# A change to a kernel

A Trainium2 kernel in raw Bass. Each change is traced through the code before it is run; then its result is given, and at the end why.

## The inputs

From the reference program:

~~~python
D_MODEL = 1024
BATCH = 1
SEQ = 512
DEPTH = 1
DEC_BATCH = 8
DEC_SEQ = 4
PAST_LEN = 2048
PAGE_SIZE = 128
HEAD_DIM = 64
D_ATT = D_MODEL
N_ATT_HEADS = D_ATT // HEAD_DIM
D_SSM = D_MODEL
N_SSM_HEADS = D_SSM // HEAD_DIM
N_SSM_GROUPS = 2
D_STATE = 128
CONV_WIDTH = 4
CONV_DIM = D_SSM + 2 * N_SSM_GROUPS * D_STATE
SSD_CHUNK = 128
D_MIX = D_ATT + D_SSM
DILATED_CONFIGS = ((128, 1), (512, 4), (2048, 16))
MAX_WINDOW = 2048
ATT_BLOCK = 128
PEER_HEADS = 8
PEER_NKEYS = 128
PEER_EXPERTS = PEER_NKEYS * PEER_NKEYS
PEER_TOPK = 16
PEER_DKEY = 256
PEER_BLOCK = 128
LN_EPS = 1e-5
RMS_EPS = 1e-5
ALPHA = (2 * DEPTH) ** 0.25
BETA = (8 * DEPTH) ** -0.25
Q_OFF = 0
K_OFF = D_ATT
V_OFF = 2 * D_ATT
Z_OFF = 3 * D_ATT
XBC_OFF = Z_OFF + D_SSM
DT_OFF = XBC_OFF + CONV_DIM
N_IN = DT_OFF + N_SSM_HEADS
kernel_name = 'hybrid_ssd_dilated_peer_step'
~~~

The reference program's inputs, by name, type and shape:

~~~text
x_prompt: float32 [1, 512, 1024]
x_sample: float32 [8, 4, 1024]
cache_k: float32 [1, 8, 2048, 16, 64]
cache_v: float32 [1, 8, 2048, 16, 64]
state_conv: float32 [1, 8, 3, 1536]
state_ssm: float32 [1, 8, 16, 64, 128]
w_in: float32 [1, 1024, 5648]
conv_w: float32 [1, 1536, 4]
conv_b: float32 [1, 1536]
dt_bias: float32 [1, 16]
a_log: float32 [1, 16]
d_skip: float32 [1, 16]
ssm_norm_g: float32 [1, 1024]
w_out: float32 [1, 2048, 1024]
ln1_g: float32 [1, 1024]
ln1_b: float32 [1, 1024]
peer_wq: float32 [1, 1024, 2048]
peer_keys: float32 [1, 2, 128, 128]
peer_u: float32 [1, 16384, 1024]
peer_v: float32 [1, 16384, 1024]
ln2_g: float32 [1, 1024]
ln2_b: float32 [1, 1024]
~~~

## The kernel

This version passes the check below. Parts that the changes do not touch are left out, as marked.

~~~python
import math
from contextlib import ExitStack
import numpy as np
import concourse.bass as bass
from concourse import mybir
F32 = mybir.dt.float32
U32 = mybir.dt.uint32
F32R = mybir.dt.float32r
I32 = mybir.dt.int32
ALU = mybir.AluOpType
ACT = mybir.ActivationFunctionType
AX = mybir.AxisListType
P = 128
D = 1024
DC = D // P
# ... lines 16 to 20 left out
TILES = QT + 1
# ... lines 22 to 32 left out
PH, PK, TOPK = 8, 128, 16
# ... lines 34 to 37 left out
SLAB = 32
GRP = 4
DT = 3
DEN = DT * P
FOLD = P // NS
RING = 8
# ... lines 44 to 61 left out
def constants():
# ... lines 63 to 90 left out
    for name, a in cols.items():
        at[name] = (n, a.shape[1])
        parts.append(a)
# ... lines 94 to 99 left out
        self.sem, self.base, self.n = sem, 0, 0
# ... lines 101 to 112 left out
def layer(nc, t):
    ctx = ExitStack()
    with ctx:
        def sem(name):
            return ctx.enter_context(nc.semaphore(name))
        KW = 256
        overlays = []
        def overlay(at, *dims, kind=F32):
            n = len(overlays)
            with nc.sbuf_tensor(f"under{n}", [P, int(at * KW)], F32):
                with nc.sbuf_tensor(f"overlay{n}", [P, int(np.prod(dims))], kind) as tensor:
                    overlays.append((tensor, dims))
# ... lines 125 to 207 left out
        def copy_cache(sp, side, x):
            src, dst = (("cache_k", "o_ks"), ("cache_vall", "o_vsall"))[side]
            cutout = lambda ap, lo: ap.rearrange("b s d -> b (s d)")[:, bass.ds(x * CHUNK + lo, CHUNK)]\
# ... lines 211 to 215 left out
        def sp_project(sp):
# ... lines 217 to 221 left out
            with sp.Fori(0, BLOCKS // 4) as x:
# ... lines 223 to 232 left out
        def act_project(act):
# ... lines 234 to 242 left out
            with act.Fori(0, 4) as x:
# ... lines 244 to 246 left out
            with act.Fori(0, 4) as x:
# ... lines 248 to 251 left out
            with act.Fori(0, 3) as x:
                for s in range(4):
                    hi(x + 8, s, (rows_ready, x * 10 + (5 if s < 2 else 10)))
        def pool_project(pool):
# ... lines 256 to 262 left out
            with pool.Fori(0, BLOCKS // 4) as x:
                for s in range(4):
                    pool.wait_ge(w_hi, x * 4 + (s + 1))
                    pool.tensor_tensor(ws[1][:, s], wraw[:, s], ws[0][:, s].bitcast(F32), ALU.subtract).then_inc(w_lo, 1)
        def dve_split_x(dve):
            for c in range(DC):
                dve.wait_ge(x_hi, c + 1)
                dve.tensor_tensor(xs[1][:, c, 0:TOK], xraw[:, c], xs[0][:, c, 0:TOK].bitcast(F32), ALU.subtract).then_inc(x_lo, 1)
            dve.wait_ge(x_hi, DC + 1)
            dve.tensor_tensor(dtw[1], dtw_raw, dtw[0].bitcast(F32), ALU.subtract).then_inc(x_lo, 1)
        def pe_project(pe):
# ... lines 274 to 282 left out
            with pe.Fori(0, FT // 4) as x:
# ... lines 284 to 292 left out
            with pe.Fori(0, VG // 2) as x:
# ... lines 294 to 302 left out
        def dve_project(dve):
# ... lines 304 to 307 left out
            with dve.Fori(0, XF // 4) as x:
# ... lines 309 to 313 left out
            with dve.Fori(0, 4) as x:
# ... lines 315 to 320 left out
            with dve.Fori(0, VG // 2) as x:
# ... lines 322 to 325 left out
        after = {}
        def dve_dt(dve):
# ... lines 328 to 339 left out
            after["ratio"] = step(dve.tensor_scalar(ratio, tmpb, 1.0, 1e-30, ALU.subtract, ALU.max))
# ... lines 341 to 973 left out
        def dve_ssd_run(dve):
            dve.wait_ge(normg_in, 16)
            dve.wait_ge(consts_in, 96)
            def differ(i):
# ... lines 978 to 982 left out
                dve_ssd.count_done(i, "wdiff", dve.tensor_tensor(wend[0:r, i], bank[0:r, b0 + 3, H:2 * H], tmpa[0:r, i], ALU.subtract))
# ... lines 984 to 1108 left out
        def layer_norm(dve, n, i, dst, work, g, b, product, loaded):
# ... lines 1110 to 1125 left out
            step(dve.tensor_scalar(x, x, mv[0:r, s, 0:1], mv[0:r, s, 1:2], ALU.subtract, ALU.mult))
# ... lines 1127 to 1231 left out
                        mm = pe.matmul(bank[0:NS, 6 + half, :], const("fold"), fsb[:, half * 512:(half + 1) * 512], start=True, stop=True)
                    mm.then_inc(mixed, 1)
                mm = tile(3, c, use(32 + c))
                mm.then_inc(mixed, 1) if c == 15 else mm.then_inc(w_used, 1)
                if c == 7:
                    turn_h(pe, 2)
                if c == 13:
                    turn_h(pe, 3)
            turn_h(pe, 4)
        def turn_h(pe, n):
            i = ORDER[n]
            pe.wait_ge(ln_step.sem, lnm["out", n])
            if n:
                pe.wait_ge(h_lo, 2 * n)
            for c in range(DC):
                mm = pe.transpose(bank[:, 4 + c // 4, (c % 4) * P:(c % 4) * P + rows(i)], h1[0:rows(i), i, c * P:(c + 1) * P],
                                  ident[0:rows(i), 0:rows(i)])
                if c % 4 == 3:
                    mm.then_inc(h_turned, 1)
        def turned_h(i, k):
            return bank[:, 4 + k, :].rearrange("p (c n) -> p c n", n=P)[:, :, 0:rows(i)]
        def low_h(dve, n):
            i = ORDER[n]
            for k in range(2):
                dve.wait_ge(h_hi, 2 * n + k + 1)
                hi, lo = (x[:, 4 * k:4 * k + 4, i * P:i * P + rows(i)] for x in hh)
                dve.tensor_tensor(lo, turned_h(i, k), hi.bitcast(F32), ALU.subtract).then_inc(h_lo, 1)
        def dve_out(dve):
            dve.wait_ge(ln_in, 32)
            act_ssd.wait(dve, QT, "last_kept")
            for s in range(2):
                dve.wait_ge(hn_stored[s], 16 * (NB // 2))
            def norm(n):
                i = ORDER[n]
                def loaded():
                    dve.wait_ge(xres_in[n % 2], 16 * (n // 2 + 1))
                    dve.wait_ge(mixed, n + 1)
                    return xres[0:rows(i), n % 2]
                b0 = 6 if i == QT else 2 * (i % 2)
                layer_norm(dve, n, i, h1[0:rows(i), i], hpre, lng, lnb, bank[0:rows(i), b0:b0 + 2, :], loaded)
            norm(0)
            norm(1)
            low_h(dve, 0)
            low_h(dve, 1)
            norm(2)
            norm(3)
            low_h(dve, 2)
            low_h(dve, 3)
            norm(4)
            low_h(dve, 4)
        def act_out(act):
            for n, i in enumerate(ORDER):
                if n == 2:
                    act.wait_ge(w_used, 15 + 16)
                    act.copy(fsb.rearrange("p (b n) -> p b n", b=2), bank[:, 6:8, :]).then_inc(fold_in, 1)
                act_root(act, n, i)
                for k in range(2):
                    act.wait_ge(h_turned, 2 * n + k + 1)
                    act.copy(hh[0][:, 4 * k:4 * k + 4, i * P:i * P + rows(i)], turned_h(i, k)).then_inc(h_hi, 1)
            for g in range(1, FOLD):
                act.dma_start(h1[g * NS:(g + 1) * NS, QT], h1[0:NS, QT]).then_inc(h_folded, 16)
        h_folded = sem("h_folded")
        QF = 2 * PH
        qT, skT = cut(66, 2, TOK), cut(74, 2, P)
        uraw = [overlay(at, DC, P) for at in (75, 79, 159, 163)]
        us = overlay(84, 4, DC, P, kind=F32R), overlay(50, 4, DC, P, kind=F32R)
        u_in, u_hi, u_lo = [sem(f"u_in{s}") for s in range(4)], sem("u_hi"), sem("u_lo")
        sall = cut(10, TILES, QF, PK)
        skT_in = sem("skT_in")
        q_ready, q_kept, s_ready, s_kept = (sem(n) for n in ("q_ready", "q_kept", "s_ready", "s_kept"))
        sall_zeroed = sem("sall_zeroed")
        def sp_query(sp):
            sp.dma_start(skT, t["peer_keys"]).then_inc(skT_in, 16)
            for s in range(4):
                sp.dma_start(uraw[s], t["peer_wq"][s]).then_inc(u_in[s], 16)
            copy_cache(sp, 1, 4)
            with sp.Fori(1, QF // 4) as k:
                for s in range(4):
                    sp.wait_ge(u_lo, k * 4 + (s - 3))
                    sp.dma_start(uraw[s], t["peer_wq"][bass.ds(k * 4 + s, 1)].rearrange("f p c n -> p (f c) n")).then_inc(u_in[s], 16)
# ... lines 1312 to 1317 stand in the diff
            def lo(a, s):
                pool.wait_ge(u_hi, a + 1)
                pool.tensor_tensor(us[1][:, s], uraw[s], us[0][:, s].bitcast(F32), ALU.subtract).then_inc(u_lo, 1)
            with pool.Fori(0, (QF + 2 * AHEAD) // 4) as x:
                for s in range(4):
                    lo(x * 4 + s, s)
            pool.wait_ge(topk.sem, after["sparse"])
            def early_row(g):
                if g >= 4:
                    pool.wait_ge(erow_done, g - 3)
                pool.indirect_dma_start(ering[g % 4], None, t["peer_rows"], bass.IndirectOffsetOnAxis(ap=rows3[:, g:g + 1], axis=0))\
                    .then_inc(erow_in[g % 4], 16)
            for g in range(4):
                early_row(g)
            for n in range(DT * AHEAD):
                lo(QF + 2 * AHEAD + n, n % 4)
                if n >= 4 and n % 2 == 0 and n // 2 + 2 < EARLY_ROWS:
# ... lines 1335 to 1340 stand in the diff
            pe.wait_ge(ln_step.sem, lnm["out", QT])
            pe.sem_inc(s_ready, 2)
            def query(f, s):
                pe.wait_ge(u_lo, f + 1)
                pe.wait_ge(q_kept, f + 1)
                for half in range(2):
                    for c in range(DC):
                        mm = product(pe, bank[:, 2 * (s % 2) + half, 0:HALF], [w[:, s, c] for w in us],
                                     [h[:, c, half * HALF:(half + 1) * HALF] for h in hh], c == 0, c == DC - 1)
                mm.then_inc(q_ready, 1)
            def score(f, s):
                pe.wait_ge(q_kept, f + 3)
                pe.wait_ge(s_kept, f * 2 + 2)
                for i in range(TILES):
                    mm = pe.matmul(bank[0:rows(i), 4 + 2 * (s % 2) + i // QT, (i % QT) * P:(i % QT + 1) * P],
                                   qT[:, s % 2, i * P:i * P + rows(i)], skT[:, s % 2], start=True, stop=True)
                mm.then_inc(s_ready, 1)
            with pe.Fori(0, QF // 4) as k:
                for s in range(5):
                    if s < 4:
                        query(k * 4 + s, s)
                    if s:
                        score(k * 4 + (s - 1), s - 1)
        def act_query(act):
            act.sem_inc(q_kept, 2)
            act.wait_ge(mixed, TILES)
            for s in range(4):
                hi_of(act, s, 0)
            with act.Fori(0, QF // 4) as k:
                for s in range(4):
                    f = k * 4 + s
                    act.wait_ge(q_ready, f + 1)
                    act.wait_ge(s_ready, f + 1)
                    act.copy(qT[:, s % 2].rearrange("p (h n) -> p h n", h=2), bank[:, 2 * (s % 2):2 * (s % 2) + 2, 0:HALF]).then_inc(q_kept, 1)
                    hi_of(act, s, k + 1)
        def dve_query(dve):
            dve.sem_inc(s_kept, 4)
            dve.wait_ge(sall_zeroed, 1)
            with dve.Fori(0, QF // 4) as k:
                for s in range(4):
                    f = k * 4 + s
                    dve.wait_ge(s_ready, f + 3)
                    dve.tensor_copy(sall[:, 0:QT, bass.ds(f, 1)].rearrange("p i o n -> p i (o n)"),
                                    bank[:, 4 + 2 * (s % 2), :].rearrange("p (i n) -> p i n", n=P)).then_inc(s_kept, 1)
                    dve.tensor_copy(sall[0:NS, QT, bass.ds(f, 1)].rearrange("p o n -> p (o n)"), bank[0:NS, 5 + 2 * (s % 2), 0:P]).then_inc(s_kept, 1)
        K8 = 8
        sc, sv = cut(100, QF, PK), cut(108, QF, TOPK)
        su = cut(109, QF, TOPK).bitcast(U32)
        si = cut(110, QF, TOPK)
        FULL = TOPK // 2
        CAND = TOPK + (FULL - 1) * FULL + TOPK - FULL
        cand = cut(111, PH, CAND)
        cv, cu, ca = cut(119, PH, TOPK), cut(119.5, PH, TOPK).bitcast(U32), cut(120, PH, TOPK).bitcast(U32)
        caf = cut(120.5, 2, PH, TOPK)
        cb_ = cut(121.5, PH, TOPK).bitcast(U32)
        first_, last_, row_ = cut(114, PH, TOPK), cut(114.5, PH, TOPK), cut(115, PH, TOPK)
        hot = cut(122, PH, TOPK, TOPK)
        chosen = cut(130, 3, PH * TOPK)
        hsum, hrec = cut(131.5, PH), cut(131.6, PH)
        slotT = cut(133, 3, DEN)
        rows3, w3, gate3 = cut(138, SLOTS).bitcast(U32), cut(139, SLOTS), cut(138.5, SLOTS)
        rows4, gate4 = cut(140, SLOTS).bitcast(U32), cut(140.5, SLOTS)
        rowsS, gateS, wS = cut(139.5, SLOTS_S).bitcast(U32), cut(139.625, SLOTS_S), cut(139.75, SLOTS_S)
        PER_ROWS, APART = TOPK // 2, 14
        EARLY_ROWS = DT * PER_ROWS
        ering = [cut(34 + 4 * r, D) for r in range(4)]
        erow_in, erow_done, h_copied = [sem(f"erow_in{s}") for s in range(4)], sem("erow_done"), sem("h_copied")
        picked, gate_exp, ch_turned, ch_kept = sem("picked"), sem("gate_exp"), sem("ch_turned"), sem("ch_kept")
        topk = Steps(sem("topk"))
        PER_TILE = 1 + 5 * QF + 4 + 5 * PH + 11 + 2 * 3 + 3
        SPARSE_TILE = PER_TILE + 2
        cv2 = cut(132, PH, TOPK)
        def dve_topk(dve):
            step = topk
            dve.wait_ge(s_kept, 2 * QF + 4)
            NEGBIG = -3.0e38
            fences = []
            searched = [0]
            def between(row):
                searched[0] += 1
                if row and searched[0] % APART == 0 and searched[0] // APART <= PER_ROWS:
                    row(searched[0] // APART - 1)
            def fence():
                step.wait(dve)
                fences.append(0)
# ... lines 1426 to 1441 left out
            def tile(scores, exps, kept, row=None):
                searched[0] = 0
                step(dve.tensor_copy(sc, scores))
                step.wait(dve)
                top16(lambda f: sc[:, f], PK, lambda f, k: sv[:, f, K8 * k:K8 * k + K8], lambda f, k: su[:, f, K8 * k:K8 * k + K8], QF, row)
                step.wait(dve)
                step(dve.tensor_copy(si, su))
                v = sv.rearrange("p (h s) k -> p h s k", s=2)
                spread = lambda x, n: x.unsqueeze(3).to_broadcast([P, PH, x.shape[2], n])
                step(dve.tensor_tensor(cand[:, :, 0:TOPK], v[:, :, 0, 0:1].to_broadcast([P, PH, TOPK]), v[:, :, 1], ALU.add))
                step(dve.tensor_tensor(cand[:, :, TOPK:CAND - FULL].rearrange("p h (a b) -> p h a b", b=FULL), spread(v[:, :, 0, 1:FULL], FULL),
                                       v[:, :, 1, 0:FULL].unsqueeze(2).to_broadcast([P, PH, FULL - 1, FULL]), ALU.add))
                step(dve.tensor_tensor(cand[:, :, CAND - FULL:], v[:, :, 0, FULL:], v[:, :, 1, 0:1].to_broadcast([P, PH, FULL]), ALU.add))
                step.wait(dve)
                top16(lambda f: cand[:, f], CAND, lambda f, k: cv[:, f, K8 * k:K8 * k + K8],
                      lambda f, k: cu[:, f, K8 * k:K8 * k + K8], PH, row)
                step.wait(dve)
                step(dve.tensor_scalar(ca, cu, 3, None, ALU.logical_shift_right))
                step(dve.tensor_scalar(cb_, cu, 7, None, ALU.bitwise_and))
                step.wait(dve)
                step(dve.tensor_copy(caf[:, 0], ca))
                step(dve.tensor_copy(caf[:, 1], cb_))
                step.wait(dve)
                step(dve.scalar_tensor_tensor(last_, caf[:, 0], float(FULL + 1), caf[:, 1], ALU.is_equal, ALU.mult))
                step(dve.tensor_scalar(first_, caf[:, 0], 1.0, float(FULL), ALU.is_equal, ALU.mult))
                step(dve.tensor_scalar(row_, caf[:, 0], -1.0, 0.0, ALU.add, ALU.max))
                step.wait(dve)
                step(dve.tensor_tensor(caf[:, 0], row_, last_, ALU.add))
                step(dve.tensor_tensor(first_, first_, last_, ALU.subtract))
                step.wait(dve)
                step(dve.tensor_tensor(caf[:, 1], caf[:, 1], first_, ALU.add))
                step(dve.tensor_tensor(cv2, cv, cv[:, :, 0:1].to_broadcast([P, PH, TOPK]), ALU.subtract))
                shifted = step.n
                step.wait(dve)
                if kept is not None:
                    dve.wait_ge(ch_turned, kept)
                iv = si.rearrange("p (h s) k -> p h s k", s=2)
                for side in range(2):
                    step(dve.tensor_tensor(hot, caf[:, side].unsqueeze(3).to_broadcast([P, PH, TOPK, TOPK]),
                                           const("iota")[:, 0:TOPK].unsqueeze(1).unsqueeze(1).to_broadcast([P, PH, TOPK, TOPK]), ALU.is_equal))
                    step.wait(dve)
                    step(dve.tensor_tensor(hot, hot, iv[:, :, side].unsqueeze(2).to_broadcast([P, PH, TOPK, TOPK]), ALU.mult))
                    step.wait(dve)
                    step(dve.tensor_reduce(chosen[:, side].rearrange("p (h k) -> p h k", k=TOPK), hot, AX.X, ALU.add))
                    step.wait(dve)
                dve.wait_ge(gate_exp, exps)
                step(dve.tensor_reduce(hsum, cv2, AX.X, ALU.add))
                step.wait(dve)
                step(dve.reciprocal(hrec, hsum))
                step.wait(dve)
                step(dve.tensor_tensor(chosen[:, 2].rearrange("p (h k) -> p h k", k=TOPK), cv2,
                                       hrec.unsqueeze(2).to_broadcast([P, PH, TOPK]), ALU.mult))
                step.wait(dve)
                return shifted
            for s, (i, r, to, gates) in enumerate(((DT, P, rows3, gate3), (QT, NS, rows4, gate4))):
                shifted = tile(sall[:, i], s + 1, None)
                if s == 0:
                    after["shifted_sparse"] = shifted
                step(dve.scalar_tensor_tensor(to[0:r], chosen[0:r, 0], float(PK), chosen[0:r, 1], ALU.mult, ALU.add))
                step(dve.tensor_copy(gates[0:r], chosen[0:r, 2]))
                step.wait(dve)
            after["sparse"] = step.base + step.n
            dve.wait_ge(h_copied, 1)
            with dve.Fori(0, DT) as i:
                step.enter(i, PER_TILE)
                def early_dot(r):
                    at = ering[r % 4].rearrange("p (b n) -> p b n", b=2)
                    dve.wait_ge(erow_in[r % 4], i * (16 * PER_ROWS // 4) + 16 * (r // 4 + 1))
                    dve.scalar_tensor_tensor(at, at, 1.0, bank[:, 4:6, :], ALU.mult, ALU.mult, accum_out=w3[:, bass.ds(i * PER_ROWS + r, 1)]).then_inc(erow_done, 1)
                after["shifted"] = step.outer + tile(sall[:, bass.ds(i, 1)].rearrange("p o f n -> p (o f) n"), i + 3, i + 1, early_dot)
            step.leave(DT)
            after["topk"] = after["sparse"] + DT * PER_TILE
        AHEAD = 16
        EARLY, SLABS = AHEAD * TILES, DEN // SLAB
        UPS = 3
        TAIL = EARLY + SLABS * UPS
        ORDER_IN_SLAB = (("u", 0, 0), 0, ("u", 0, 1), 1, 2, ("u", 1, 0), 3, ("u", 1, 1), 4, 5, ("u", 2, 0), 6, ("u", 2, 1), 7)
        LEAD, KEEP_LAG = 2, 3
        slab = [cut(10, PK, SLAB), cut(26, PK, SLAB)]
        aring = cut(66, 4, DEN)
        hot_a, hot_b = cut(100, 2, 4, P), cut(104, 2, 4, P)
# ... lines 1523 to 1529 stand in the diff
        row_in = [sem(f"row_in{r}") for r in range(RING)]
        row_done = sem("row_done")
# ... lines 1532 to 1539 stand in the diff
            pool.wait_ge(folded, 16 * 2 * FOLD)
            pool.wait_ge(erow_done, EARLY_ROWS)
            tables = (t["peer_rows"], t["peer_v"].rearrange("a p n -> (a p) n"))
            def gather(g):
                table, j = tables[(g + EARLY_ROWS) // UROWS], (g + EARLY_ROWS) % UROWS
                at = rows3[:, j:j + 1] if j < SLOTS else rowsS[:, j - SLOTS:j - SLOTS + 1]
# ... lines 1546 to 1552 stand in the diff
                sp.sem_inc(a_stored[s], 16)
            for s in range(2):
                sp.sem_inc(slab_stored[s], 16)
            def fetch(a, s, free):
                sp.wait_ge(*free)
                sp.dma_start(uraw[s], t["peer_u"][bass.ds(a, 1)].rearrange("a p c n -> p (a c) n")).then_inc(u_in[s], 16)
            def keep(a, s, g):
                sp.wait_ge(gelu_done, a + 5)
                sp.dma_start(t["act"][bass.ds(g, 1), :, s].rearrange("g p n -> p (g n)"), aring[:, s]).then_inc(a_stored[s], 16)
            for s in range(4):
                fetch(s, s, (u_lo, s + (QF - 3)))
            with sp.Fori(0, EARLY // 4) as x:
                for s in range(4):
                    fetch(x * 4 + (s + 4), s, (u_lo, x * 4 + (s + QF + 1)))
                    keep(x * 4 + s, s, x)
            def keep_slab(n):
                sp.wait_ge(g_kept, n * GS + (GS + 4))
# ... lines 1570 to 1576 stand in the diff
                if n:
                    keep_slab(n - 1)
                for k in range(UPS):
                    next_row(EARLY + n * UPS + k)
            sp.wait_ge(slab_stored[0], 16 * (1 + SLABS // 2))
            for k in range(GRP):
                sp_rows(sp, 0, 0, k)
            sp.wait_ge(hot_ready, DEN // 4)
            for s in range(4):
                sp.wait_ge(a_stored[s], 32)
            sp_gelus(sp, 0, 0)
            keep_slab(SLABS - 1)
            for a in range(TAIL, PK):
                next_row(a)
                if a == TAIL + 3:
                    sp.wait_ge(slab_stored[1], 16 * (1 + SLABS // 2))
                    sp_gates(sp, 0, 0)
            for a in range(PK - KEEP_LAG, PK):
                keep(a, a % 4, a // 4)
        def act_up(act):
            act.wait_ge(s_ready, QF + 2)
            act.wait_ge(s_kept, 2 * QF + 4)
            act.copy(bank[:, 4:6, :], h1[:, DT].rearrange("p (b n) -> p b n", b=2)).then_inc(h_copied, 1)
            act.sem_inc(ch_kept, 1)
            act.sem_inc(gelu_done, 4)
            act.sem_inc(g_kept, 4)
            def gelu(a, s, q):
                act.wait_ge(u_done, a + 1)
                act.wait_ge(a_stored[s], q * 16 + 16)
                act.activation(aring[:, s], bank[:, s, 0:DEN], ACT.Gelu).then_inc(gelu_done, 1)
            def block(i, shifted):
                for n in range(AHEAD):
                    a, q = i * AHEAD + n, i * (AHEAD // 4) + n // 4
                    gelu(a, n % 4, q)
                    hi_of(act, n % 4, q + (QF // 4 + 1))
                    if n == AHEAD - 6:
                        act.wait_ge(topk.sem, shifted)
                        act.activation(cv2, cv2, ACT.Exp).then_inc(gate_exp, 1)
            with act.Fori(0, 2) as i:
                block(i, i * SPARSE_TILE + after["shifted_sparse"])
            with act.Fori(0, DT) as i:
                block(i + 2, i * PER_TILE + after["shifted"])
                act.wait_ge(ch_turned, i + 2)
                act.copy(slotT[:, :, bass.ds(i * P, P)], bank[:, 6, 0:3 * P].rearrange("p (j n) -> p j n", j=3)).then_inc(ch_kept, 1)
            act.wait_ge(topk.sem, after["sparse"])
            for g in range(FOLD):
                for dst, src in ((rowsS, rows4), (gateS, gate4)):
                    act.dma_start(dst[g * NS:(g + 1) * NS], src[0:NS, g * SLOTS_S:(g + 1) * SLOTS_S]).then_inc(folded, 16)
            def next_row(a):
                gelu(a, a % 4, a // 4)
                if a + 4 < PK:
                    hi_of(act, a % 4, (QF + a) // 4 + 1)
            for n in range(SLABS):
                act.wait_ge(slab_stored[n % 2], 16 * (n // 2 + 1))
                for what in ORDER_IN_SLAB:
                    if isinstance(what, tuple):
                        if what[2] == 1:
                            next_row(EARLY + n * UPS + what[1])
                        continue
                    w = n * GS + what
                    act.wait_ge(g_done, w + 3)
                    act.copy(slab[n % 2][:, :, 4 * what:4 * what + 4].rearrange("p a n -> p n a"),
                             bank[:, 4 + w % 4, :].rearrange("p (n a) -> p n a", a=P)).then_inc(g_kept, 1)
            for a in range(TAIL, PK):
                next_row(a)
        def pe_up(pe):
            pe.sem_inc(ch_turned, 1)
            pe.sem_inc(g_done, 2)
            pe.wait_ge(q_kept, QF + 2)
            pe.wait_ge(s_kept, 2 * QF + 4)
            def up(a, s, low):
                pe.wait_ge(*low)
                pe.wait_ge(gelu_done, a + 1)
                for c in range(DC):
                    mm = product(pe, bank[:, s, 0:DEN], [w[:, s, c] for w in us], [h[:, c, 0:DEN] for h in hh], c == 0, c == DC - 1)
                mm.then_inc(u_done, 1)
            with pe.Fori(0, 2 * AHEAD // 4) as x:
                for s in range(4):
                    up(x * 4 + s, s, (u_lo, x * 4 + (s + QF + 1)))
            with pe.Fori(0, DT) as i:
                for n in range(AHEAD):
                    a = i * AHEAD + (2 * AHEAD + n)
                    up(a, n % 4, (u_lo, a + (QF + 1)))
                pe.wait_ge(topk.sem, i * PER_TILE + (after["sparse"] + PER_TILE))
                pe.wait_ge(ch_kept, i + 1)
                for j in range(3):
                    mm = pe.transpose(bank[:, 6, j * P:(j + 1) * P], chosen[:, j], ident)
                mm.then_inc(ch_turned, 1)
            pe.wait_ge(ch_kept, DT + 1)
# ... lines 1666 to 1672 stand in the diff
                if k == 1:
                    mm.then_inc(u_done, 1)
            for n in range(SLABS):
                for what in ORDER_IN_SLAB:
                    if isinstance(what, tuple):
                        half_up(EARLY + n * UPS + what[1], what[2])
                        continue
                    w = n * GS + what
                    pe.wait_ge(hot_ready, w + 1)
                    pe.wait_ge(g_kept, w + 1)
                    for j in range(4):
                        mm = pe.matmul(bank[:, 4 + w % 4, j * P:(j + 1) * P], hot_b[:, w % 2, j], hot_a[:, w % 2, j], start=True, stop=True)
                    mm.then_inc(g_done, 1)
            for a in range(TAIL, PK):
                for k in range(2):
                    half_up(a, k)
        def dot(dve, r, turn, h, w, j):
            dve.wait_ge(row_in[r], turn * 16 + 16)
            dve.scalar_tensor_tensor(gring[r], gring[r], 1.0, h, ALU.mult, ALU.mult, accum_out=w[:, bass.ds(j, 1)]).then_inc(row_done, 1)
        def weighted_row(dve, r, turn, acc, w, j, g):
            dve.wait_ge(row_in[r], turn * 16 + 16)
            dve.wait_ge(row_done, g)
            dve.scalar_tensor_tensor(acc, gring[r], w[:, bass.ds(j, 1)], acc, ALU.mult, ALU.add).then_inc(row_done, 1)
        def dve_onehots(dve):
# ... lines 1697 to 1706 stand in the diff
                    dve.wait_ge(g_done, w + 1)
                    dve.tensor_tensor(hot_a[:, w % 2], const("iota").unsqueeze(1).to_broadcast([P, 4, P]),
                                      slotT[:, 0, w * 4:w * 4 + 4].unsqueeze(2).to_broadcast([P, 4, P]), ALU.is_equal)
                    for j in range(4):
# ... lines 1711 to 1723 stand in the diff
        ga = overlay(50, 8, DEN, kind=F32R), overlay(62, 8, DEN, kind=F32R)
        agrp = [cut(at, GRP, DEN) for at in (132, 142)]
        ggrp = [cut(at, GRP * DEN) for at in (26, 32)]
        vraw, vs = overlay(10, 4, D), (overlay(152, 8, D, kind=F32R), overlay(75, 8, D, kind=F32R))
        prod = [overlay(184, DEN), overlay(140, DEN)]
        acc3, accS = cut(38, D), cut(148, D)
        a_in, gate_in = [sem(f"a_in{s}") for s in range(2)], [sem(f"gate_in{s}") for s in range(2)]
        vraw_in = [sem(f"vraw_in{s}") for s in range(4)]
        v_hi, v_lo, ga_hi, ga_lo, weighted, vp_done = (sem(n) for n in ("v_hi", "v_lo", "ga_hi", "ga_lo", "weighted", "vp_done"))
        w_gelu, w_ready, acc_zeroed = sem("w_gelu"), sem("w_ready"), sem("acc_zeroed")
        PAIRS = GROUPS // 2
        DONE = SLAB_ROWS + TAIL_ROWS
        LATE_ROWS = 2 * UROWS - EARLY_ROWS - DONE
        def sp_rows(sp, x, par, k):
            a = x * 8 + (par * GRP + k)
            sp.wait_ge(v_lo, a + 1)
            sp.dma_start(vraw[:, k], t["peer_v"][bass.ds(a, 1)].rearrange("a p n -> p (a n)")).then_inc(vraw_in[k], 16)
        def sp_gelus(sp, x, par):
            g = x * 2 + par
            sp.wait_ge(weighted, g * GRP + 4)
            sp.dma_start(agrp[par], t["act"][bass.ds(g, 1)].rearrange("g p k n -> p (g k) n")).then_inc(a_in[par], 16)
        def sp_gates(sp, x, par):
            g = x * 2 + par
            sp.dma_start(ggrp[par].rearrange("p (s a n) -> p s (a n)", a=GRP, n=SLAB),
                         t["gate"].rearrange("s p a n -> p s (a n)")[:, :, bass.ds(g * (GRP * SLAB), GRP * SLAB)])\
                .then_inc(gate_in[par], 16)
        def sp_values(sp):
            for s in range(2):
                sp.wait_ge(slab_stored[s], 16 * (1 + SLABS // 2))
            for s in range(4):
                sp.wait_ge(a_stored[s], 16 * (GROUPS + 1))
            sp.wait_ge(u_done, PK)
            def group(x, par):
                sp_gelus(sp, x, par)
                sp_gates(sp, x, par)
                for k in range(GRP):
                    sp_rows(sp, x, par, k)
            group(0, 1)
            with sp.Fori(1, PAIRS) as x:
                for par in range(2):
                    group(x, par)
            sp.wait_ge(copied, 16 * 32)
        def act_values(act):
            for s in range(4):
                act.wait_ge(a_stored[s], 16 * (GROUPS + 1))
            def pair(x):
                for j in range(8):
                    par, k = j // GRP, j % GRP
                    act.wait_ge(vp_done, x * 8 + (j + 1))
                    act.wait_ge(vraw_in[k], x * 32 + (16 * par + 16))
# ... lines 1774 to 1788 stand in the diff
            pe.wait_ge(gelu_done, PK + 4)
            pe.wait_ge(g_kept, SLABS * GS + 4)
            def pair(x, first=False, last=False):
                for j in range(8):
                    pe.wait_ge(ga_lo, x * 8 + (j + 3))
                    pe.wait_ge(v_lo, x * 8 + (j + 5))
                    for i in range(DT):
                        for half in range(2):
                            mm = product(pe, bank[:, 2 * i + half, :], [w[:, j, i * P:(i + 1) * P] for w in ga],
                                         [v[:, j, half * 512:(half + 1) * 512] for v in vs], first and j == 0, last and j == 7)
                    mm.then_inc(vp_done, 1)
            pair(0, first=True)
            with pe.Fori(1, PAIRS - 1) as x:
                pair(x)
            pair(PAIRS - 1, last=True)
        def dve_values(dve):
            dve.sem_inc(ga_lo, 2)
            dve.wait_ge(slab_stored[0], 16 * (1 + SLABS // 2))
            dve.wait_ge(slab_stored[1], 16 * (1 + SLABS // 2))
            dve.wait_ge(u_done, PK)
            dve.wait_ge(g_done, SLABS * GS + 2)
            for s in range(4):
                dve.wait_ge(a_stored[s], 16 * (GROUPS + 1))
            dve.memset(acc3, 0.0).then_inc(acc_zeroed, 1)
            dve.memset(accS, 0.0).then_inc(acc_zeroed, 1)
            def gate_rows(n, w, gates):
                dve.wait_ge(w_gelu, n)
                dve.tensor_tensor(w, w, gates, ALU.mult).then_inc(w_ready, 1)
                dve.wait_ge(w_ready, n)
            def late_row(r):
                g = DONE + r
                j = g + EARLY_ROWS
                if j == UROWS:
                    dve.wait_ge(acc_zeroed, 2)
                    gate_rows(1, w3, gate3)
                if j == UROWS + SLOTS:
                    dve.wait_ge(folded, 16 * 2 * FOLD)
                    gate_rows(2, wS, gateS)
                if j < SLOTS:
                    dot(dve, g % RING, g // RING, h1[:, DT], w3, j)
                elif j < UROWS:
                    if j == SLOTS:
                        dve.wait_ge(h_folded, 16 * (FOLD - 1))
                    dot(dve, g % RING, g // RING, h1[:, QT], wS, j - SLOTS)
                elif j < UROWS + SLOTS:
                    weighted_row(dve, g % RING, g // RING, acc3, w3, j - UROWS, g)
                else:
                    weighted_row(dve, g % RING, g // RING, accS, wS, j - UROWS - SLOTS, g)
            for a in range(PK):
                par, k, j = a // GRP % 2, a % GRP, a % 8
                rows_here = range(a * LATE_ROWS // PK, (a + 1) * LATE_ROWS // PK)
                if k == 0:
                    dve.wait_ge(a_in[par], 16 * (a // 8 + 1))
                    dve.wait_ge(gate_in[par], 16 * (a // 8 + 1))
                dve.wait_ge(ga_lo, a + 1)
                dve.tensor_tensor(prod[j % 2].rearrange("p (s n) -> p s n", n=SLAB),
                                  agrp[par][:, k].rearrange("p (s n) -> p s n", n=SLAB),
                                  ggrp[par].rearrange("p (s a n) -> p s a n", a=GRP, n=SLAB)[:, :, k], ALU.mult).then_inc(weighted, 1)
                dve.wait_ge(v_hi, a + 1)
                dve.tensor_tensor(vs[1][:, j], vraw[:, k], vs[0][:, j].bitcast(F32), ALU.subtract).then_inc(v_lo, 1)
                for r in rows_here[0:1]:
                    late_row(r)
                dve.wait_ge(ga_hi, a + 1)
                dve.tensor_tensor(ga[1][:, j], prod[j % 2], ga[0][:, j].bitcast(F32), ALU.subtract).then_inc(ga_lo, 1)
                for r in rows_here[1:]:
                    late_row(r)
        ln2_in, y_stored = sem("ln2_in"), [sem(f"y_stored{s}") for s in range(2)]
        unfolded = sem("unfolded")
        lng2, lnb2, hpre2, yres = cut(108, D), cut(112, D), cut(116, 2, D), cut(124, 2, D)
        LAST = (DT, QT, 0, 1, 2)
        def sp_final(sp):
            sp.wait_ge(row_done, 2 * UROWS - EARLY_ROWS)
            sp.dma_start(lng2, t["ln2_g"]).then_inc(ln2_in, 16)
            sp.dma_start(lnb2, t["ln2_b"]).then_inc(ln2_in, 16)
            for n, i in enumerate(LAST):
                sp.wait_ge(ln_step.sem, lnm["out", TILES + n])
                s = (TILES + n) % 2
                sp.dma_start(t["o_y"][i * P:i * P + rows(i)], yres[0:rows(i), s]).then_inc(y_stored[s], 16)
            sp.wait_ge(y_stored[1], 48)
            sp.wait_ge(y_stored[0], 32)
        def pe_final(pe):
            pe.wait_ge(row_done, 2 * UROWS - EARLY_ROWS)
# ... lines 1871 to 1873 left out
        def dve_final(dve):
            dve.wait_ge(ln2_in, 32)
            for n, i in enumerate(LAST):
                def loaded(n=n, i=i):
                    if i == DT:
                        dve.wait_ge(row_done, 2 * UROWS - EARLY_ROWS)
                    elif i == QT:
                        dve.wait_ge(unfolded, 1)
                    else:
                        dve.wait_ge(vp_done, PK + 8)
# ... lines 1884 to 1952 left out
def lay_out(a):
# ... lines 1954 to 1960 left out
    ins = {
# ... lines 1962 to 1978 left out
        "peer_u": f["peer_u"][0].reshape(PK, PK, DC, P).transpose(0, 3, 2, 1),
        "peer_v": f["peer_v"][0].reshape(PK, PK, D),
# ... lines 1981 to 1990 left out
def kernel(**inputs):
# ... lines 1992 to 1997 left out
    t["gate"] = nc.dram_tensor("gate", (DEN // SLAB, P, PK, SLAB), F32, kind="Internal").ap()
    t["act"] = nc.dram_tensor("act", (PK // GRP, P, GRP, DEN), F32, kind="Internal").ap()
# ... lines 2000 to 2012 left out
~~~

## The check

Each version is built for the chip and then run in the instruction-level simulator with its race detector on. The run must end, and the outputs must be finite and agree with the reference within bounds. A version can fail by a data race, a semaphore race, a deadlock, NaN or inf, wrong values, a read of memory that it has not written, or a refusal by the build. The simulator fills memory that was never written with NaN and refuses most reads of bytes that still belong to an earlier tile.

## Change 1, to the kernel above

~~~diff
--- before.py
+++ after.py
@@ -1312,6 +1312,7 @@
         def hi_of(act, s, q):
             act.wait_ge(u_in[s], q * 16 + 16)
             act.copy(us[0][:, s], uraw[s]).then_inc(u_hi, 1)
+        query_lo = []
         def pool_query(pool):
             pool.wait_ge(mixed, TILES)
             pool.memset(sall[:, QT], 0.0).then_inc(sall_zeroed, 1)
@@ -1335,6 +1336,7 @@
                     early_row(n // 2 + 2)
             for s in range(LEAD):
                 lo(QF + EARLY + s, s)
+            query_lo.append(lo)
         def pe_query(pe):
             pe.wait_ge(h_lo, 2 * TILES)
             pe.wait_ge(skT_in, 16)
@@ -1523,7 +1525,6 @@
         gring = [cut(108 + 4 * r, D) for r in range(6)] + [cut(42, D), cut(46, D)]
         a_stored = [sem(f"a_stored{s}") for s in range(4)]
         u_done, gelu_done = sem("u_done"), sem("gelu_done")
-        u_lo2 = sem("u_lo2")
         hot_ready, g_done, g_kept = (sem(n) for n in ("hot_ready", "g_done", "g_kept"))
         slab_stored = [sem(f"slab_stored{s}") for s in range(2)]
         folded = sem("folded")
@@ -1532,8 +1533,9 @@
         GS = SLAB // 4
         GROUPS = PK // GRP
         UROWS = SLOTS + SLOTS_S
-        ROW_TURNS = (2, 5, 7)
+        ROW_TURNS = (1, 2, 4, 5, 7)
         SLAB_ROWS, TAIL_ROWS = SLABS * len(ROW_TURNS), (PK - TAIL) * 2
+        DONE_ROWS = SLAB_ROWS + TAIL_ROWS
         def pool_gather(pool):
             pool.wait_ge(topk.sem, after["topk"])
             pool.wait_ge(ch_turned, DT + 1)
@@ -1546,7 +1548,19 @@
                 if g >= RING:
                     pool.wait_ge(row_done, g - RING + 1)
                 pool.indirect_dma_start(gring[g % RING], None, table, bass.IndirectOffsetOnAxis(ap=at, axis=0)).then_inc(row_in[g % RING], 16)
-            for g in range(2 * UROWS - EARLY_ROWS):
+            def low(a):
+                if EARLY + LEAD <= a < PK:
+                    query_lo[0](QF + a, a % 4)
+            for g in range(RING):
+                gather(g)
+            g = RING
+            for a in range(EARLY, PK):
+                low(a + LEAD)
+                for k in range(2):
+                    if g < DONE_ROWS and (a >= TAIL or k * UPS + (a - EARLY) % UPS < len(ROW_TURNS)):
+                        gather(g)
+                        g += 1
+            for g in range(g, 2 * UROWS - EARLY_ROWS):
                 gather(g)
         def sp_up(sp):
             for s in range(4):
@@ -1570,7 +1584,7 @@
                 sp.dma_start(t["gate"][n], slab[n % 2]).then_inc(slab_stored[n % 2], 16)
             def next_row(a):
                 if a + 4 < PK:
-                    fetch(a + 4, a % 4, (u_lo, QF + a + 1) if a < EARLY + LEAD else (u_lo2, a - (EARLY + LEAD) + 1))
+                    fetch(a + 4, a % 4, (u_lo, QF + a + 1))
                 if a >= EARLY + KEEP_LAG:
                     keep(a - KEEP_LAG, (a - KEEP_LAG) % 4, (a - KEEP_LAG) // 4)
             for n in range(SLABS):
@@ -1666,7 +1680,7 @@
             def half_up(a, k):
                 s = a % 4
                 if k == 0:
-                    pe.wait_ge(*((u_lo, QF + a + 1) if a < EARLY + LEAD else (u_lo2, a - (EARLY + LEAD) + 1)))
+                    pe.wait_ge(*((u_lo, QF + a + 1)))
                     pe.wait_ge(gelu_done, a + 1)
                 for c in range(k * DC // 2, (k + 1) * DC // 2):
                     mm = product(pe, bank[:, s, 0:DEN], [w[:, s, c] for w in us], [h[:, c, 0:DEN] for h in hh], c == 0, c == DC - 1)
@@ -1697,10 +1711,6 @@
             dve.sem_inc(weighted, 8)
             dve.sem_inc(v_lo, 4)
             dve.wait_ge(ch_kept, DT + 1)
-            def low(a):
-                if EARLY + LEAD <= a < PK:
-                    dve.wait_ge(u_hi, QF + a + 1)
-                    dve.tensor_tensor(us[1][:, a % 4], uraw[a % 4], us[0][:, a % 4].bitcast(F32), ALU.subtract).then_inc(u_lo2, 1)
             for n in range(SLABS):
                 for k in range(GS):
                     w = n * GS + k
@@ -1711,13 +1721,10 @@
                         at = lambda row: slotT[:, row, w * 4 + j:w * 4 + j + 1]
                         mm = dve.tensor_scalar(hot_b[:, w % 2, j], const("iota"), at(1), at(2), ALU.is_equal, ALU.mult)
                     mm.then_inc(hot_ready, 1)
-                    if k in (0, 3, 6):
-                        low(EARLY + n * UPS + k // 3 + LEAD)
                     if k in ROW_TURNS:
                         g = n * len(ROW_TURNS) + ROW_TURNS.index(k)
                         dot(dve, g % RING, g // RING, h1[:, DT], w3, g + EARLY_ROWS)
             for a in range(TAIL, PK):
-                low(a + LEAD)
                 for k in range(2):
                     g = SLAB_ROWS + (a - TAIL) * 2 + k
                     dot(dve, g % RING, g // RING, h1[:, DT], w3, g + EARLY_ROWS)
@@ -1774,15 +1781,15 @@
                     act.copy(vs[0][:, j], vraw[:, k]).then_inc(v_hi, 1)
                     act.wait_ge(weighted, x * 8 + (j + 9))
                     act.copy(ga[0][:, j], prod[j % 2]).then_inc(ga_hi, 1)
-            with act.Fori(0, 5) as x:
+            with act.Fori(0, 3) as x:
                 pair(x)
             act.wait_ge(row_done, SLOTS - EARLY_ROWS)
             act.activation(w3, w3, ACT.Gelu).then_inc(w_gelu, 1)
-            with act.Fori(5, 7) as x:
+            with act.Fori(3, 6) as x:
                 pair(x)
             act.wait_ge(row_done, UROWS - EARLY_ROWS)
             act.activation(wS, wS, ACT.Gelu).then_inc(w_gelu, 1)
-            with act.Fori(7, PAIRS) as x:
+            with act.Fori(6, PAIRS) as x:
                 pair(x)
         def pe_values(pe):
             pe.sem_inc(vp_done, 8)
~~~

### Trace

**Step 1. The hunks in order.**
- 1312 and 1335: `query_lo` is created, and `pool_query` appends its closure `lo` to it.
- 1523: semaphore `u_lo2` goes.
- 1532: `ROW_TURNS` goes from 3 to 5 entries; `DONE_ROWS` is new.
- 1546: `pool_gather` interleaves `low(a)` with gathers. It touches `uraw`, `us[1]`, `u_hi`, `u_lo`, `gring`, `row_in`, `row_done`.
- 1570 and 1666: SP's fetch and PE's `half_up` wait on `u_lo` for all a.
- 1697 and 1711: DVE loses `low` and its `u_hi` waits, and does five dots per slab.
- 1774: ACT's `pair` loops are cut at 3 and 6, not 5 and 7. This moves the Gelus of `w3` and `wS`.

**Step 2. Numbers.** QF=16, AHEAD=16, DEN=384, SLABS=12. TILES=5 follows from 512 rows (the QT line is left out), so EARLY=80 and TAIL=80+36=116. SLOTS is left out; 8·16=128 fits `chosen`, and FOLD=4 gives SLOTS_S=32, UROWS=160. EARLY_ROWS=24. Now SLAB_ROWS=60, TAIL_ROWS=24, DONE=84, LATE_ROWS=320-24-84=212. The dots in `dve_onehots` reach j=83+24=107, inside the 128 columns of `w3`. The sum 84+212=296 equals the number of gathers, so the ring counts agree.

**Step 3. Does `u_lo` continue the count?** `pool_query` performs 48 `lo` calls in the Fori, 48 in the `DT * AHEAD` loop and 2 for LEAD: 98. The first new call is `low(82)`, hence `lo(98, 2)`, which raises `u_lo` to 99. PE waits for `QF + a + 1` = 99 at a=82. The last is `low(127)`, giving 144, and PE waits 144. For a=126 and 127, `low(a + LEAD)` is 128 and 129 and is skipped. Slot 98%4=2 equals 82%4. Only Pool increments `u_lo`, so no wait can be met by a different engine's increment.

**Step 4. Are the operands of `lo` safe on Pool?** It reads `uraw[s]` and `us[0][:, s]` and writes `us[1][:, s]`, all SBUF, the same instruction form Pool already ran. `pool.wait_ge(u_hi, a + 1)` stands before it. `hi_of` for a+4 follows `gelu(a)`, which waited `u_done` a+1, so PE has finished reading `us[1]` of that slot. SP refills `uraw[s]` only after `u_lo` reaches QF+a+1. The Trainium skill's GPSIMD page warns that consecutive Pool instructions do not order the Q7 cores; here each instruction reads only what ACT and DMA wrote and touches a different slot, so the warning does not bite.

**Step 5. How many gathers does the new loop issue?** Gathers 0..7 come first with no wait. In a slab, `k * 3 + (a - 80) % 3 < 5` gives 2, 2, 1 at remainders 0, 1, 2. After a=115, g=8+60=68. The tail adds 2 per a until 84 at a=123; `g < DONE_ROWS` then stops it while the lows continue. The last loop issues 84..295. Each g appears once and in order, and `gather(g)` waits `row_done` ≥ g-7, the release of its ring slot.

**Step 6. Can Pool block on a gather while DVE, PE or ACT needs a later `low`?** Take a=80+3n. `low(82+3n)` is issued, then g=8+5n and 9+5n need `row_done` 5n+1 and 5n+2. Dot 5n+1 is at k=2, after hot 8n+2, whose `g_done` wait needs matmul 8n. Matmul 8n follows `("u",0,0)`, which needs `u_lo` for 80+3n only: already done.
At a=81+3n, g up to 11+5n needs dot 5n+3 at k=5, hence matmul 8n+3, after `("u",1,0)`: `low(81+3n)` is done.
At a=82+3n, g=12+5n needs dot 5n+4 at k=7, hence matmul 8n+5, after `("u",1,1)`: done too. No edge points forward to a later `low`.

**Step 7. The other direction: can `low` wait for something that needs later gathers?** `low(a+2)` needs `u_hi` from ACT's `next_row(a-2)`. For a=82+3n that is `("u",0,1)`, behind copy 8n. That copy needs hot 8n, so DVE must have done 5n dots; Pool has issued 8+5n+4 gathers by then. For n=0, a=80, `low(82)` needs `hi_of` made by `gelu(78)` in the block loop. For a=115, `low(117)` needs SP's fetch at `next_row(113)`, behind `keep_slab(10)`, which needs 88 copies and at most 55 dots. At a=116, `low(118)` needs SP `next_row(114)`. In the tail, SP's `sp_rows` waits `v_lo` up to 4, met by DVE's `sem_inc(v_lo, 4)`; `hot_ready` 96 needs matmul 93 and the dots before it, all gathered. For a=120, `low(122)` needs fetch(122) in SP's `next_row(118)`, after `keep_slab(11)`; the final copies need no tail `low`. The cycle question closes in both directions.

**Step 8. What did DVE's removed waits protect?** They ordered DVE after `u_hi`. `dve_values` writes `vs[1]` (75 to 107) over `uraw`, `us[0]` and the hot buffers. It first waits `u_done` PK and `g_done`; `u_done` 128 follows PE's wait on `u_lo` 144, which follows Pool's last read. ACT's writes to `ga[0]` (50 to 62) and `vs[0]` (152 to 184) follow its own `gelu(127)`, which waited `u_done` 128. SP's `uraw` writes carry the `u_lo` wait. `prod[1]` at 140 covers `rows4`; the ACT folds that read it are behind Pool's `folded` wait, then gathers, then `row_in` on DVE.

**Step 9. Do the moved Gelus have complete data and no cycle?** The first waits `row_done` 104: dot g=103, r=19, at DVE a=12 (12·212//128=19). ACT has run pairs 0..2, through a=23, so DVE can reach a=12. g=103 is j=127, the last `w3` column. DVE needs `w_gelu` 1 at g=136, r=52, in a=31 after `ga_hi` 32; ACT passes the Gelu before x=3.
The second waits 136: g=135, r=51, the first row of a=31, while ACT has run through a=47. `w_gelu` 2 is needed at g=264, r=180, near a=109. `w3` (139 to 139.5) and `wS` (139.75) do not overlap, so DVE's `wS` dots may run beside the first Gelu.

**Step 10. Names.** `query_lo[0]` needs `pool_query` traced before `pool_gather`. The call order is left out; the data flow of Pool's stream requires that order. Whether `u_lo2` is used in unprinted lines cannot be seen. `DONE_ROWS` equals the existing `DONE`, which `late_row` uses.

**Step 11. Weighing.** No fault was found. The riskiest new access is Pool's `us[1]` write between gathers, closed by `pool.wait_ge(u_hi, a + 1)` behind `gelu`'s `u_done` wait. The residual risk is a stall cycle in the interleave, which steps 6 and 7 do not show. The forecast is that the version passes.

Verdict before the run: it passes the check (chance of passing: 88 in 100).

### Result

The version passed the check. It also gave the right result on a Trainium2 chip.

## Why change 1 passed

A near version deadlocked:

~~~text
DeadlockException: Deadlock detected!
simulate(): machine quiescent with 7 timeline(s) still parked — deadlock:
  Core 0: ACT waits for DVE, DVE waits for ACT.
  The program has branches, so an instruction said to be still to come may never run.
  Core 0: ACT is stuck at I-6597 (TensorCopy, kernel.py:1783): weighted (Sem245) is 40 and must be >= 41. DVE I-3727 (TensorTensor, kernel.py:1851) would add 1, but comes 4 instructions after I-3719, where DVE is stuck; 95 more instructions would add to it.
[cut]
~~~

From that version to this one:

~~~diff
--- before.py
+++ after.py
@@ -1782,13 +1782,13 @@
                     act.wait_ge(weighted, x * 8 + (j + 9))
                     act.copy(ga[0][:, j], prod[j % 2]).then_inc(ga_hi, 1)
-            with act.Fori(0, 5) as x:
+            with act.Fori(0, 3) as x:
                 pair(x)
             act.wait_ge(row_done, SLOTS - EARLY_ROWS)
             act.activation(w3, w3, ACT.Gelu).then_inc(w_gelu, 1)
-            with act.Fori(5, 7) as x:
+            with act.Fori(3, 6) as x:
                 pair(x)
             act.wait_ge(row_done, UROWS - EARLY_ROWS)
             act.activation(wS, wS, ACT.Gelu).then_inc(w_gelu, 1)
-            with act.Fori(7, PAIRS) as x:
+            with act.Fori(6, PAIRS) as x:
                 pair(x)
         def pe_values(pe):
~~~

The tightest place is the `w3` Gelu, which ACT issues between two `pair` loops while DVE waits for it inside its late rows. `DONE` is now 60 + 24 = 84, so the row with `j == UROWS` (160, `g` 136) is late row 52. `LATE_ROWS` is 212, so block `a` = 31 holds rows 51 and 52, and row 52 runs `gate_rows(1, w3, gate3)`, with `dve.wait_ge(w_gelu, n)`, before DVE can form the product of block 32.

With `with act.Fori(0, 5) as x:` ACT must finish block 39 before the Gelu. Block 32 needs `weighted` 41, and DVE has given 8 + 32 = 40. That is the message's `weighted (Sem245) is 40 and must be >= 41`, with ACT and DVE waiting on each other. DVE's own wait is cut from the message, which says only that DVE waits for ACT; of DVE's waits on ACT between the products of blocks 31 and 32, `v_hi` 32 and `ga_hi` 32 are already met by an ACT that stands in block 32, which leaves `w_gelu`.

`with act.Fori(0, 3) as x:` puts the Gelu after block 23. Its wait, `row_done` 104, is met by late row 19 in block 12, which DVE reaches without a Gelu. With three `ROW_TURNS`, `DONE` was 60 and the same row fell in block 41, past block 39, so the cut at 5 held. The deciding rule, from the code: the Gelu must precede any ACT block whose product follows DVE's gate wait.

The trace in hindsight. The forecast was right. Step 9 decided it: it put the gate wait at late row 52 in block 31 and the Gelu before `x` = 3, and both recount correctly, as do rows 19, 51 and 180 in blocks 12, 31 and 109. SLOTS = 128 in step 2 rested on a left-out line; the stall at 40 agrees with it. The call order and unseen uses of `u_lo2` in step 10 rested on left-out lines; the successful build settles both. The passing run also bears out steps 6 and 7 on the gather interleave. What the cut at 5 would do was not asked in the trace.

To carry over. When rows move from one phase of a kernel to an earlier one, recompute the block in which the consumer first waits for a result, and check that the producing engine issues it before it needs that consumer's next block.
